# A change to a kernel

A Trainium2 kernel in raw Bass. Each change is traced through the code before it is run; then its result is given, and at the end why.

## The inputs

From the reference program:

~~~python
D_MODEL = 1024
BATCH = 1
SEQ = 256
DEPTH = 4
N_MIXERS = 3
N_FOX_LAYERS = (DEPTH + 2) // 3
N_HGRN_LAYERS = (DEPTH + 1) // 3
N_CONV_LAYERS = DEPTH // 3
FOX_HEADS = 16
FOX_HEAD_DIM = D_MODEL // FOX_HEADS
FOX_BLOCK = 128
FOX_IN_WIDTH = 3 * D_MODEL + FOX_HEADS
FORGET_BIAS_INIT = 1.0
HGRN_EXPAND = 128
HGRN_HEADS = D_MODEL // HGRN_EXPAND
HGRN_KEY_DIM = HGRN_EXPAND
HGRN_VAL_DIM = D_MODEL // HGRN_HEADS
HGRN_KEY_WIDTH = HGRN_HEADS * HGRN_KEY_DIM
HGRN_VAL_WIDTH = HGRN_HEADS * HGRN_VAL_DIM
HGRN_IN_WIDTH = 2 * HGRN_KEY_WIDTH + 2 * HGRN_VAL_WIDTH
HGRN_CHUNK = 64
CONV_WIDTH = 3
N_GROUPS = 4
EXPERTS_PER_GROUP = 8
N_EXPERTS = N_GROUPS * EXPERTS_PER_GROUP
TOP_K = 2
EXPERT_DIM = 256
DEEPNORM_ALPHA = (2 * DEPTH) ** 0.25
DEEPNORM_BETA = (8 * DEPTH) ** -0.25
LN_EPS = 1e-5
RMS_EPS = 1e-6
kernel_name = 'hybrid_fox_hgrn2_shortconv_hmoe_deepnorm'
_drawn_inputs = setup_inputs
def setup_inputs(seed: int = 0) -> dict:
    key = jax.random.key(seed)
    ks = jax.random.split(key, 22)
    d = D_MODEL
    return {
        'x': _normal(ks[0], (BATCH, SEQ, d), 1.0),
        'ln_mix_g': 1.0 + _normal(ks[1], (DEPTH, d), 0.02),
        'ln_mix_b': _normal(ks[2], (DEPTH, d), 0.02),
        'ln_ffn_g': 1.0 + _normal(ks[3], (DEPTH, d), 0.02),
        'ln_ffn_b': _normal(ks[4], (DEPTH, d), 0.02),
        'fox_w_in': _normal(ks[5], (N_FOX_LAYERS, d, FOX_IN_WIDTH), d ** -0.5),
        'fox_b_f': FORGET_BIAS_INIT + _normal(ks[6], (N_FOX_LAYERS, FOX_HEADS), 0.1),
        'fox_w_out': _normal(ks[7], (N_FOX_LAYERS, d, d), d ** -0.5 * DEEPNORM_BETA),
        'hgrn_w_in': _normal(ks[8], (N_HGRN_LAYERS, d, HGRN_IN_WIDTH), d ** -0.5),
        'hgrn_lb_logits': _normal(ks[9], (DEPTH, HGRN_KEY_WIDTH), 0.1),
        'hgrn_norm_g': 1.0 + _normal(ks[10], (N_HGRN_LAYERS, HGRN_VAL_DIM), 0.02),
        'hgrn_w_out': _normal(ks[11], (N_HGRN_LAYERS, HGRN_VAL_WIDTH, d), HGRN_VAL_WIDTH ** -0.5 * DEEPNORM_BETA),
        'conv_w_in': _normal(ks[12], (N_CONV_LAYERS, d, 3 * d), d ** -0.5),
        'conv_w': _normal(ks[13], (N_CONV_LAYERS, CONV_WIDTH, d), CONV_WIDTH ** -0.5),
        'conv_w_out': _normal(ks[14], (N_CONV_LAYERS, d, d), d ** -0.5 * DEEPNORM_BETA),
        'moe_w_group': _normal(ks[15], (DEPTH, d, N_GROUPS), d ** -0.5),
        'moe_b_group': _normal(ks[16], (DEPTH, N_GROUPS), 0.01),
        'moe_w_expert': _normal(ks[17], (DEPTH, d, N_EXPERTS), d ** -0.5),
        'moe_b_expert': _normal(ks[18], (DEPTH, N_EXPERTS), 0.01),
        'moe_w_gate': _normal(ks[19], (DEPTH, N_EXPERTS, d, EXPERT_DIM), d ** -0.5),
        'moe_w_up': _normal(ks[20], (DEPTH, N_EXPERTS, d, EXPERT_DIM), d ** -0.5),
        'moe_w_down': _normal(ks[21], (DEPTH, N_EXPERTS, EXPERT_DIM, d), EXPERT_DIM ** -0.5 * DEEPNORM_BETA),
    }
def setup_inputs(seed=0):
    import zlib
    import numpy as np
    out = dict(_drawn_inputs(seed))
    spreads = {}
    factors = {'fox_b_f': 3.877,
     'hgrn_lb_logits': 6.402,
     'hgrn_norm_g': 7.12,
     'moe_b_group': 8.0,
     'moe_b_expert': 8.0}
    for name, (base, spread) in spreads.items():
        noise = np.random.default_rng([zlib.crc32(name.encode()), seed]).standard_normal(out[name].shape)
        drawn = base * np.exp(spread * noise) if base else spread * noise
        out[name] = __import__('jax').numpy.asarray(drawn.astype(out[name].dtype))
    for name, factor in factors.items():
        out[name] = (out[name] * factor).astype(out[name].dtype)
    return out
~~~

## The kernel

This version passes the check below. Parts that the changes do not touch are left out, as marked.

~~~python
import math
from contextlib import ExitStack
import numpy as np
import concourse.bass as bass
from concourse import mybir
F32 = mybir.dt.float32
I32 = mybir.dt.int32
ACT = mybir.ActivationFunctionType
ALU = mybir.AluOpType
AX = mybir.AxisListType.X
P = 128
D = 1024
KD = D // P
T = 256
TC = T // P
DEPTH = 4
HEADS, HD = 16, 64
HH, HK = 8, 128
CW = 3
NG, EG = 4, 8
NE = NG * EG
ED = 256
FC = ED // P
HB = 512
NH = D // HB
# ... lines 26 to 28 left out
QE = 4
W = P // QE
NQ = NE // QE
NW = T // W
GU = 4
QU = GU + FC
# ... lines 35 to 40 stand in the diff
KINDS = [layer % 3 for layer in range(DEPTH)]
# ... lines 42 to 48 stand in the diff
def constants():
    i, j = np.arange(P)[:, None], np.arange(P)[None, :]
    parts = {
# ... lines 52 to 68 left out
    at, n = {}, 0
    for name, a in parts.items():
        at[name] = (n, n + a.shape[1])
# ... lines 72 to 77 stand in the diff
        self.of = {"A": 0, "V": 0}
        self.user, self.before = {}, {}
    def add(self, key, bank, drainer):
        self.no[key] = len(self.no) + 1
        self.bank[key], self.drainer[key] = bank, drainer
        self.of[drainer] += 1
        self.count[key] = self.of[drainer]
        self.before[key] = self.user.get(bank)
        self.user[bank] = key
    def mark(self, name, banks):
        self.before[name] = [self.user[b] for b in banks if b in self.user]
def plan():
    f = Fills()
    turn = [0]
    def rot(n, base=0):
        turn[0] += 1
        return base + turn[0] % n
    def transposed_x(j):
        for c in range(TC):
            for half in range(2):
                f.add(("xT", j, c, half), rot(4), "V" if (c, half) == (1, 1) else "A")
    transposed_x(-1)
# ... lines 100 to 120 stand in the diff
                f.add(("omlb", l, h), rot(8), "A")
            for h in range(NH):
                for c in range(TC):
# ... lines 124 to 161 left out
FILLS = plan()
def build(nc, a, out):
    with ExitStack() as ctx:
        def sb(name, shape, dt=F32):
            return ctx.enter_context(nc.sbuf_tensor(name, shape, dt))
        def sem(name):
            return ctx.enter_context(nc.semaphore(name))
        ring = sb("ring", [P, RING, UNIT])
        x = sb("x", [P, TC, D])
# ... lines 171 to 178 stand in the diff
        taps = sb("taps", [P, CW, KD])
        most = sb("most", [P, DEPTH], I32)
        psum = ctx.enter_context(nc.psum_tensor("psum", [P, 8, HB], F32))
        def table(name):
            return const[:, CONST_AT[name][0]:CONST_AT[name][1]]
        ident, ones, tri, strict = (table(n) for n in ("ident", "ones", "tri", "strict"))
# ... lines 185 to 187 left out
        def region(t, at, shape):
            n = int(np.prod(shape))
            v = t[:, at:at + n]
            if len(shape) == 1:
                return v
            names = "abcd"[:len(shape)]
            spec = f"p ({' '.join(names)}) -> p {' '.join(names)}"
            return v.rearrange(spec, **{k: s for k, s in zip(names[:-1], shape[:-1])})
        qa = region(work, 0, [HEADS, T])
# ... lines 197 to 214 stand in the diff
        i_sb = region(work, 6144, [TC, D])
        sg_sb = region(work, 8192, [TC, D])
        lbs = region(work, 10240, [2, D])
        lb_diag = region(work, 6144, [2, KD, P])
        qk = region(extra, 0, [2, TC, NL, P])
        masked = region(extra, 4096, [NL, P])
        scT = region(extra, 5120, [2, 3, P])
        square = region(extra, 5888, [TC, P])
        norm_g = region(small, 384, [HK])
        ssq = region(small, 336, [TC, HH])
# ... lines 225 to 234 stand in the diff
        silu_g = region(work, 3072, [ED])
        h_sb = region(work, 3328, [ED])
        hT = region(work, 3584, [FC + TC, P])
# ... lines 238 to 261 left out
        cmax = region(small, 236, [1])
        lb_in_sb = region(small, 240, [DEPTH, KD])
        lb_e = region(small, 272, [DEPTH, KD])
# ... lines 265 to 279 stand in the diff
        drained_by = {"A": sem("drained_act"), "V": sem("drained_dve")}
        x_ready, z_ready = sem("x_ready"), sem("z_ready")
        var_ready, seed_ready = sem("var_ready"), sem("seed_ready")
        ones_set = sem("ones_set")
        dve_step, act_step = sem("dve_step"), sem("act_step")
        lfz_ready, lfe_ready, lf_ready = sem("lfz_ready"), sem("lfe_ready"), sem("lf_ready")
        nmax_ready, p_ready = sem("nmax_ready"), sem("p_ready")
        fg_ready, log_ready = sem("fg_ready"), sem("log_ready")
        lbx_ready, lbe_ready, diag_ready = sem("lbx_ready"), sem("lbe_ready"), sem("diag_ready")
# ... lines 289 to 291 left out
        pad_set, y_conv = sem("pad_set"), sem("y_conv")
        dge_ready, ege_ready, picked_ready, most_ready = (sem(n) for n in ("dge_ready", "ege_ready", "picked_ready", "most_ready"))
        MOE = ("sel_ready", "gathered", "xw_ready", "silu_ready", "h_ready", "hT_filled", "hT_ready",
               "y_filled", "y0_ready", "y1_ready", "sel_made")
        first = {n: sem(f"{n}_1") for n in MOE}
        more = {n: sem(f"{n}_n") for n in MOE + ("combined", "shifted")}
        first["unit_used"], more["unit_used"] = unit_used, sem("unit_used_n")
        more_in = [sem(f"more_in{s}") for s in range(RING)]
# ... lines 300 to 302 left out
        def filled(key):
            return bank_filled, FILLS.no[key]
        def drained(key):
            return drained_by[FILLS.drainer[key]], FILLS.count[key]
        def bank(key, n=HB, at=0):
            return psum[:, FILLS.bank[key], at:at + n]
        def landed(n):
# ... lines 310 to 319 stand in the diff
                        return (out_half0, l + 1) if m == IN_UNITS[kind] else (z_ready, TC * (2 * l + 1))
                    name = {0: "qqkkvv", 1: "ffqqiigg", 2: "bbcchh"}[kind][m]
                    if name in "vig" or (kind == 1 and name == "f"):
# ... lines 323 to 332 left out
        def _(sp):
            w_in = {0: a["fox_w_in"], 1: a["hgrn_w_in"], 2: a["conv_w_in"]}
            w_out = {0: a["fox_w_out"], 1: a["hgrn_w_out"], 2: a["conv_w_out"]}
            def mixer(l):
                kind, j = KINDS[l], KINDS[:l].count(KINDS[l])
                for m in range(MIX_UNITS[kind]):
                    n = MIX_BASE[l] + m
                    if m < IN_UNITS[kind]:
                        col = (HGRN_ORDER[m] if kind == 1 else m) * HB
                        src = w_in[kind][j].rearrange("(p k) c -> p k c", k=KD)[:, :, col:col + HB]
                    else:
                        col = (m - IN_UNITS[kind]) * HB
                        src = w_out[kind][j].rearrange("(k p) c -> p k c", p=P)[:, :, col:col + HB]
                    dst = slot(n).rearrange("p (k c) -> p k c", k=KD)
                    if n >= RING:
                        sp.wait_ge(*used(n - RING))
# ... lines 349 to 384 stand in the diff
                experts(l)
                runs = more_path(sp, l, runs, experts_more)
                sp.wait_ge(more["unit_used"], runs * (MORE * QU) + FREE)
            for c in range(TC):
                sp.wait_ge(x_ready, TC * (2 * DEPTH - 1) + c + 1)
                sp.dma_start(out[0, c * P:(c + 1) * P, :], x[:, c, :]).then_inc(out_written, 16)
# ... lines 391 to 403 stand in the diff
                    pool.wait_ge(x_ready, TC * j)
                for g, name in enumerate(names):
                    pool.dma_start(affine[:, g, :], a[name][l].partition_broadcast(P)).then_inc(affine_in, 16)
# ... lines 407 to 417 stand in the diff
                pool.dma_start(w_router[:, :, 0:NG], a["moe_w_group"][l].rearrange("(p k) c -> p k c", k=KD)).then_inc(w_r_in, 16)
# ... lines 419 to 424 stand in the diff
                    pool.dma_start(qa[65:66, :, :], cum[0:HEADS, 0:1, :]).then_inc(cum_in, 16)
                    pool.dma_start(ka[64:65, :, :], cum[0:HEADS, 1:2, :]).then_inc(cum_in, 16)
                elif kind == 1:
                    for h in range(HH):
                        pool.wait_ge(*drained(("E", l, h, TC - 1, 1)))
# ... lines 430 to 439 left out
        def _(pe):
# ... lines 441 to 465 left out
            def weights_unit(l, n, name, m0):
                pe.wait_ge(*landed(n))
                w = slot(n).rearrange("p (k c) -> p k c", k=KD)
                for m in range(2):
                    key = (name, l, m0 + m)
                    free(key)
                    for s in range(2):
                        at = (2 * m + s) * P
                        for k in range(KD):
                            last = nc.tensor.matmul(bank(key, T, s * T), w[:, k, at:at + P], xT[:, k, :],
                                                    start=(k == 0), stop=(k == KD - 1))
                    last.then_inc(bank_filled, 1)
# ... lines 478 to 492 left out
            def output_projection(l, lhs):
                for h in range(NH):
# ... lines 495 to 497 left out
                    for c in range(TC):
                        for k in range(KD):
                            last = nc.tensor.matmul(psum[:, 4 + NH * c + h, :], lhs[:, k, c * P:(c + 1) * P], w[:, k, :],
# ... lines 501 to 503 left out
                    if h == 0:
                        last.then_inc(out_half0, 1)
            def o_transposes(l, ready):
                for c in range(TC):
                    pe.wait_ge(*ready(c))
                    for half in range(2):
                        transposes(("oT", l, c, half),
# ... lines 511 to 516 stand in the diff
                for c in range(TC):
                    for k in range(KD):
                        last = nc.tensor.matmul(bank(key, HEADS, c * HEADS), xT[:, k, c * P:(c + 1) * P], wf[:, k, :],
# ... lines 520 to 531 stand in the diff
                                 start=False, stop=True).then_inc(bank_filled, 1)
                for m in range(2):
                    tokens_unit(l, base + 4 + m, "v", m)
                pe.wait_ge(*drained(("q", l, 3)))
# ... lines 536 to 558 stand in the diff
                        pair = slice((g // 2) * P, (g // 2 + 1) * P)
                        nc.tensor.matmul(bank(key, P), pT[:, g % 2, 0:P], v_sb[:, 0, pair], start=True, stop=True)
                        nc.tensor.matmul(bank(key, P, P), pT[:, g % 2, P:T], v_sb[:, 0, pair], start=True, stop=False)
                        nc.tensor.matmul(bank(key, P, P), pT[:, g % 2, T:3 * P], v_sb[:, 1, pair],
                                         start=False, stop=True).then_inc(bank_filled, 1)
                o_transposes(l, lambda c: drained(("O", l, HEADS - 1)))
# ... lines 565 to 652 left out
            def gather(sems, n, par, half):
                pe.wait_ge(sems["sel_ready"], n + 1)
                pe.wait_ge(sems["xw_ready"], n * 2 + (half + FREE))
                for i in range(4):
                    for c in range(TC):
                        xk = x[:, c, :].rearrange("p (m k) -> p k m", k=KD)[:, 4 * half + i, :]
# ... lines 659 to 671 stand in the diff
                            rows = slice(W * e, W * (e + 1))
                            last = nc.tensor.matmul(psum[rows, 0, :].rearrange("p (t f) -> p t f", t=2),
                                                    xw[:, par, k, rows], w[:, e, kk],
                                                    start=(k == 0), stop=(k == KD - 1))
                    last.then_inc(sems["unit_used"], 1)
                if ahead:
                    gather(sems, n + 1, 1 - par, 0)
# ... lines 679 to 682 left out
                for c in range(TC):
                    last = nc.tensor.transpose(psum[:, 3, (FC + c) * P:(FC + c + 1) * P], selg[:, par, c, :], ident)
                last.then_inc(sems["hT_filled"], 1)
                if ahead:
                    gather(sems, n + 1, 1 - par, 1)
# ... lines 688 to 696 stand in the diff
                            last = nc.tensor.matmul(psum[rows, 2 + h, :], hT[:, j, rows], w[:, e, h * HB:(h + 1) * HB],
                                                    start=(j == 0), stop=(j == FC - 1))
                        if h == 0 and j == FC - 1:
                            last.then_inc(sems["y_filled"], 1)
                    last.then_inc(sems["unit_used"], 1)
                pe.wait_ge(sems["y0_ready"], n + (1 + FREE))
                pe.wait_ge(sems["y1_ready"], n + (1 + FREE))
                for c in range(TC):
                    for h in range(NH):
                        last = nc.tensor.matmul(psum[:, 4 + NH * c + h, :], hT[:, FC + c, :], y_sb[:, h * HB:(h + 1) * HB],
                                                start=False, stop=last_quad, skip_group_check=True)
                    if last_quad and sems is first:
                        last.then_inc(z_ready, 1)
# ... lines 710 to 734 stand in the diff
                wait_xT(2 * l - 1)
                if KINDS[l] == 0:
                    attention(l, KINDS[:l].count(0))
# ... lines 738 to 759 left out
                nc.tensor.matmul(bank(key, NE, 2 * NE), ones, picked[:, 1, :], start=False, stop=True).then_inc(bank_filled, 1)
                free(("moe banks", l))
                experts(l)
                runs = more_path(pe, l, runs, experts_more)
                if l < DEPTH - 1:
# ... lines 765 to 772 stand in the diff
                ins.then_inc(act_step, 1)
                act.wait_ge(act_step, steps[0])
            def drain(key, dst, src, func=ACT.Copy, **kw):
                act.wait_ge(*filled(key))
                nc.scalar.activation(dst, src, func, **kw).then_inc(drained_by["A"], 1)
# ... lines 778 to 795 left out
            def attention(l, j):
# ... lines 797 to 799 left out
                nc.scalar.activation(lf_t, lf_t, ACT.Ln, bias=1.0).then_inc(lfe_ready, 1)
                for m in range(4):
                    key = ("q", l, m)
                    act.wait_ge(*filled(key))
                    for s in range(2):
                        ins = nc.scalar.activation(qa[0:HD, 4 * m + s:4 * m + s + 3:2, :],
                                                   psum[HD * s:HD * (s + 1), FILLS.bank[key], :].rearrange("p (m t) -> p m t", m=2),
                                                   ACT.Copy, scale=HD ** -0.5)
                    ins.then_inc(drained_by["A"], 1)
# ... lines 809 to 824 stand in the diff
                    for s, name in enumerate(("lb", "omlb")):
                        drain((name, l, h), lbs[:, s, h * HB:(h + 1) * HB], bank((name, l, h)))
                for h in range(NH):
                    for c in range(TC):
                        drain(("fg", l, h, c), fg[:, c, h * HB:(h + 1) * HB], bank(("fg", l, h, c)), ACT.Sigmoid)
                for m in range(4):
                    drain(("q", l, m), qT[:, 2 * m:2 * m + 2, :], bank(("q", l, m)).rearrange("p (m t) -> p m t", m=2))
# ... lines 832 to 842 left out
                for h in range(HH + 2):
# ... lines 844 to 851 left out
                    if h >= 2:
                        g = h - 2
                        act.wait_ge(*filled(("pv", l, g)))
                        act.wait_ge(ssq_ready, g)
                        for c in range(TC):
                            ins = nc.scalar.activation(square[:, c, :], bank(("pv", l, g), P, c * P), ACT.Square,
                                                       accum_out=ssq[:, c, g:g + 1])
                        ins.then_inc(ssq_ready, 1)
# ... lines 860 to 866 stand in the diff
                act.wait_ge(sems["gathered"], n * 2 + half + 1)
                nc.scalar.activation(xw[:, par, 4 * half:4 * half + 4, :], psum[:, 1, :].rearrange("p (k s) -> p k s", k=4),
                                     ACT.Copy).then_inc(sems["xw_ready"], 1)
            def quad(sems, n, par, ahead):
                act.wait_ge(sems["unit_used"], n * QU + (GU + spare(sems)))
                nc.scalar.activation(silu_g, psum[:, 0, 0:ED], ACT.Silu).then_inc(sems["silu_ready"], 1)
                if ahead:
                    tokens(sems, n + 1, 1 - par, 0)
                    tokens(sems, n + 1, 1 - par, 1)
                act.wait_ge(sems["unit_used"], n * QU + (QU + spare(sems)))
                nc.scalar.activation(y_sb[:, HB:D], psum[:, 3, :], ACT.Copy).then_inc(sems["y1_ready"], 1)
# ... lines 878 to 885 left out
            def experts_more(l, runs):
                with act.Fori(0, NW - 1) as w:
                    with act.Fori(0, NQ) as q:
                        n = runs * MORE + w * NQ + q
                        tokens(more, n, 0, 0)
                        tokens(more, n, 0, 1)
                        quad(more, n, 0, False)
            for sems in (first, more):
                act.sem_inc(sems["xw_ready"], FREE)
                act.sem_inc(sems["y1_ready"], FREE)
            act.wait_ge(lbx_ready, 1)
            nc.scalar.activation(lb_e, lb_e, ACT.Exp).then_inc(lbe_ready, 1)
            x_drains(-1)
            runs = 0
            for l in range(DEPTH):
                if KINDS[l] == 0:
                    attention(l, KINDS[:l].count(0))
                elif KINDS[l] == 1:
# ... lines 904 to 916 left out
        def _(dve):
# ... lines 918 to 928 left out
                v.tensor_copy(xT[:, 4:8, P:T], bank(key).rearrange("p (k t) -> p k t", k=4)).then_inc(drained_by["V"], 1)
# ... lines 930 to 957 left out
            def attention(l, j):
# ... lines 959 to 968 left out
                for m in range(4):
                    key = ("k", l, m)
                    dve.wait_ge(*filled(key))
                    for s in range(2):
                        ins = v.tensor_copy(ka[0:HD, 4 * m + s:4 * m + s + 3:2, :],
                                            psum[HD * s:HD * (s + 1), FILLS.bank[key], :].rearrange("p (m t) -> p m t", m=2))
                    ins.then_inc(drained_by["V"], 1)
                key = ("cum", l)
                dve.wait_ge(*filled(key))
# ... lines 978 to 996 stand in the diff
                        dve.wait_ge(*filled(key))
                        for c in range(TC):
                            ins = v.tensor_scalar(o_sb[:, c, g * HD:(g + 1) * HD], bank(key, HD, c * P + (g % 2) * HD),
                                                  rsum[:, g % 2, c:c + 1], None, ALU.mult)
                        ins.then_inc(drained_by["V"], 1)
                o_drains(l)
            def lower_bounds():
                l = KINDS.index(1)
                dve.wait_ge(lb_in, 16)
                step(v.tensor_reduce(lb_m, lb_in_sb.rearrange("p r k -> p k r"), AX, ALU.max))
                v.tensor_tensor(lb_e, lb_in_sb, lb_m.unsqueeze(1).to_broadcast([P, DEPTH, KD]),
                                ALU.subtract).then_inc(lbx_ready, 1)
                dve.wait_ge(lbe_ready, 1)
                step(v.tensor_reduce(lb_s, lb_e.rearrange("p r k -> p k r"), AX, ALU.add))
                step(v.reciprocal(lb_s, lb_s))
                step(v.tensor_reduce(lb_m, lb_e[:, 1:l + 1, :].rearrange("p r k -> p k r"), AX, ALU.add))
                step(v.tensor_tensor(lb_v[:, 0, :], lb_m, lb_s, ALU.mult))
                step(v.tensor_scalar(lb_v[:, 1, :], lb_v[:, 0, :], -1.0, 1.0, ALU.mult, ALU.add))
# ... lines 1015 to 1071 left out
            def convolution(l):
                dve.wait_ge(taps_in, 16 * CW)
                dve.wait_ge(pad_set, 1)
                for m in range(4):
                    key = ("h", l, m)
# ... lines 1077 to 1083 stand in the diff
                        for k in (2 * m, 2 * m + 1):
                            z, tap = zT[:, k, w:w + T], taps[:, w, k:k + 1]
                            if w == 0:
                                ins = v.tensor_scalar(yT[:, k, :], z, tap, None, ALU.mult)
                            else:
                                ins = v.scalar_tensor_tensor(out=yT[:, k, :], in0=z, scalar=tap, in1=yT[:, k, :],
# ... lines 1090 to 1150 left out
            def quad(sems, n, ahead):
                if ahead:
                    ahead()
                dve.wait_ge(sems["silu_ready"], n + 1)
                v.tensor_tensor(h_sb, silu_g, psum[:, 0, ED:2 * ED], ALU.mult).then_inc(sems["h_ready"], 1)
                dve.wait_ge(sems["hT_filled"], n + (1 + FREE))
                v.tensor_copy(hT, psum[:, 3, :].rearrange("p (i s) -> p i s", i=FC + TC)).then_inc(sems["hT_ready"], 1)
                dve.wait_ge(sems["y_filled"], n + 1)
                v.tensor_copy(y_sb[:, 0:HB], psum[:, 2, :]).then_inc(sems["y0_ready"], 1)
# ... lines 1160 to 1169 left out
            def experts_more(l, runs):
                dve.wait_ge(z_ready, TC * (2 * l + 2))
                with dve.Fori(0, NW - 1) as w:
                    v.tensor_scalar(rank, rank, float(-W), None, ALU.add).then_inc(more["shifted"], 1)
                    with dve.Fori(0, NQ) as q:
                        n = runs * MORE + w * NQ + q
                        dve.wait_ge(more["shifted"], runs * (NW - 1) + w + 1)
                        dve.wait_ge(more["combined"], n + FREE)
                        select(more, n, q * QE, 0)
                        quad(more, n, None)
            for sems in (first, more):
                dve.sem_inc(sems["h_ready"], FREE)
                dve.sem_inc(sems["y0_ready"], FREE)
            lower_bounds()
            x_drains(-1)
            runs = 0
            for l in range(DEPTH):
                if KINDS[l] == 0:
                    attention(l, KINDS[:l].count(0))
                elif KINDS[l] == 1:
# ... lines 1190 to 1215 left out
~~~

## The check

Each version is built for the chip and then run in the instruction-level simulator with its race detector on. The run must end, and the outputs must be finite and agree with the reference within bounds. A version can fail by a data race, a semaphore race, a deadlock, NaN or inf, wrong values, a read of memory that it has not written, or a refusal by the build. The simulator fills memory that was never written with NaN and refuses most reads of bytes that still belong to an earlier tile.

## Change 1, to the kernel above

~~~diff
--- before.py
+++ after.py
@@ -35,6 +35,7 @@
 UNIT = 4096
 RING = 6
 assert QU % RING == 0
+EARLY = 3
 WINDOW_LIMIT = W
 MORE = (NW - 1) * NQ
 FREE = 1
@@ -42,7 +43,7 @@
 IN_UNITS = {0: 6, 1: 8, 2: 6}
 HGRN_ORDER = [2, 3, 0, 1, 4, 5, 6, 7]
 MIX_UNITS = {k: n + NH for k, n in IN_UNITS.items()}
-MIX_BASE = [sum(MIX_UNITS[k] for k in KINDS[:l]) + NQ * QU * l for l in range(DEPTH)]
+MIX_BASE = [sum(MIX_UNITS[k] for k in KINDS[:l]) + (NQ * QU - EARLY) * l for l in range(DEPTH)]
 MOE_BASE = [MIX_BASE[l] + MIX_UNITS[KINDS[l]] for l in range(DEPTH)]
 LEVELS = [64, 32, 16, 8, 4, 2, 1]
 NL = len(LEVELS) + 1
@@ -72,6 +73,7 @@
         n += a.shape[1]
     return np.concatenate([np.asarray(a, np.float32) for a in parts.values()], 1), at
 CONST, CONST_AT = constants()
+EARLY_AT = 6160
 class Fills:
     def __init__(self):
         self.no, self.bank, self.drainer, self.count = {}, {}, {}, {}
@@ -100,21 +102,22 @@
     for l in range(DEPTH):
         kind = KINDS[l]
         if kind == 0:
-            f.add(("f", l), rot(8), "V")
             for name, drainer in (("q", "A"), ("k", "V")):
                 for m in range(4):
                     f.add((name, l, m), rot(8), drainer)
+                if name == "q":
+                    f.add(("f", l), rot(8), "V")
             f.add(("cum", l), rot(8), "V")
             for h in range(NH):
                 for c in range(TC):
                     f.add(("v", l, h, c), rot(8), "A")
-            for h in range(HEADS + 2):
+            for h in range(HEADS + 3):
                 if h < HEADS:
                     f.add(("S", l, h), rot(8), "V")
-                if 1 <= h <= HEADS:
-                    f.add(("PT", l, h - 1), rot(8), "A")
-                if h >= 2:
-                    f.add(("O", l, h - 2), rot(8), "V")
+                if 2 <= h < HEADS + 2:
+                    f.add(("PT", l, h - 2), rot(8), "A")
+                if h >= 3:
+                    f.add(("O", l, h - 3), rot(8), "V")
         elif kind == 1:
             for h in range(NH):
                 f.add(("lb", l, h), rot(8), "A")
@@ -171,8 +174,8 @@
         xT = sb("xT", [P, KD, T])
         affine = sb("affine", [P, 2, D])
         const = sb("const", [P, CONST.shape[1]])
-        work = sb("work", [P, 12288])
-        extra = sb("extra", [P, 6144])
+        work = sb("work", [P, EARLY_AT + EARLY * UNIT])
+        extra = work[:, 12288:]
         small = sb("small", [P, 512])
         w_router = sb("w_router", [P, KD, NG + NE])
         b_router = sb("b_router", [P, DEPTH, NG + NE])
@@ -197,18 +200,17 @@
         ka = region(work, 4096, [HEADS, T])
         v_sb = region(work, 8192, [TC, D])
         o_sb = region(work, 10240, [TC, D])
-        sm = region(extra, 0, [2, 384])
-        pexp = region(extra, 768, [2, 384])
-        pT = region(extra, 1536, [2, 384])
-        cum = region(extra, 2304, [2, T])
-        lf = region(extra, 2816, [TC, HEADS])
-        lf_t = region(extra, 2848, [TC, HEADS])
-        lf_z = region(extra, 2880, [TC, HEADS])
-        wf = region(extra, 3072, [KD, HEADS])
-        bf = region(extra, 3200, [HEADS])
-        nmax = region(extra, 2944, [2, TC])
-        psums = region(extra, 3216, [HEADS, TC])
-        rsum = region(extra, 2952, [2, TC])
+        cum = region(work, 10240, [2, T])
+        lf = region(work, 10752, [TC, HEADS])
+        lf_t = region(work, 10784, [TC, HEADS])
+        lf_z = region(work, 10816, [TC, HEADS])
+        wf = region(work, 5504, [KD, HEADS])
+        bf = region(work, 5632, [HEADS])
+        sm = region(extra, 0, [3, 384])
+        pT = region(extra, 1152, [2, 384])
+        psums = region(extra, 1920, [HEADS, TC])
+        nmax = region(extra, 1952, [3, TC])
+        rsum = region(extra, 1958, [2, TC])
         qT = region(work, 0, [HH, T])
         kT = region(work, 2048, [HH, T])
         fg = region(work, 4096, [TC, D])
@@ -225,10 +227,9 @@
         ssq_t = region(small, 352, [TC, HH])
         rms = region(small, 368, [TC, HH])
         bT = region(work, 0, [KD, T])
-        cT = region(work, 2048, [KD, T])
-        yT = region(work, 4096, [KD, T])
         PADT = T + CW - 1
-        zT = region(work, 6144, [KD, PADT])
+        zT = region(work, 2048, [KD, PADT])
+        yT = region(work, 2048 + KD * PADT, [KD, T])
         xw = region(work, 0, [2, KD, P])
         sel = region(work, 2048, [2, TC, P])
         selg = region(work, 2560, [2, TC, P])
@@ -265,15 +266,16 @@
         lb_m = region(small, 304, [KD])
         lb_s = region(small, 312, [KD])
         lb_v = region(small, 320, [2, KD])
-        picked = region(extra, 0, [TC, NE])
-        gates = region(extra, 64, [TC, NE])
-        rank = region(extra, 128, [TC, NE])
-        a1 = region(extra, 192, [TC, NE])
-        a2 = region(extra, 256, [TC, NE])
-        le = region(extra, 320, [TC, NE])
+        picked = region(work, 5120, [TC, NE])
+        gates = region(work, 5184, [TC, NE])
+        rank = region(work, 5248, [TC, NE])
+        a1 = region(work, 5312, [TC, NE])
+        a2 = region(work, 5376, [TC, NE])
+        le = region(work, 5440, [TC, NE])
         const_in, x_in, b_in, w_r_in, wf_in, taps_in, lb_in, cum_in, norm_in = (
             sem(n) for n in ("const_in", "x_in", "b_in", "w_r_in", "wf_in", "taps_in", "lb_in", "cum_in", "norm_in"))
-        affine_in = sem("affine_in")
+        affine_in, tables_in = sem("affine_in"), sem("tables_in")
+        early_in = [sem(f"early_in{s}") for s in range(EARLY)]
         unit_in = [sem(f"unit_in{s}") for s in range(RING)]
         unit_used, out_half0 = sem("unit_used"), sem("out_half0")
         bank_filled = sem("bank_filled")
@@ -310,10 +312,12 @@
             return unit_in[n % RING], 32 * (n // RING + 1)
         def slot(n):
             return ring[:, n % RING, :]
+        def early_slot(u):
+            return region(work, EARLY_AT + u * UNIT, [UNIT])
         def used(n):
             for l in range(DEPTH):
-                if MOE_BASE[l] <= n < MOE_BASE[l] + NQ * QU:
-                    return unit_used, NQ * QU * l + n - MOE_BASE[l] + 1
+                if MOE_BASE[l] <= n < MOE_BASE[l] + NQ * QU - EARLY:
+                    return unit_used, NQ * QU * l + n - MOE_BASE[l] + EARLY + 1
                 if MIX_BASE[l] <= n < MOE_BASE[l]:
                     m, kind = n - MIX_BASE[l], KINDS[l]
                     if m >= IN_UNITS[kind]:
@@ -349,36 +353,53 @@
                     for g in range(2):
                         sp.dma_start(dst[:, 4 * g:4 * g + 4, :],
                                      src[:, 4 * g:4 * g + 4, :]).then_inc(unit_in[n % RING], 16)
-            def quad_unit(l, e0, u, s, into):
+            def quad_unit(l, e0, u, to, into):
                 if u < GU:
-                    dst = ring[:, s, :].rearrange("p (t e k) -> p t e k", t=2, e=QE)
+                    dst = to.rearrange("p (t e k) -> p t e k", t=2, e=QE)
                     step = KD // GU * ED
                     for t, w in enumerate((a["moe_w_gate"], a["moe_w_up"])):
                         src = w[l, bass.ds(e0, QE)].rearrange("e (p k) f -> p e (k f)", p=P)
                         sp.dma_start(dst[:, t], src[:, :, u * step:(u + 1) * step]).then_inc(into, 16)
                 else:
-                    dst = ring[:, s, :].rearrange("p (e c) -> p e c", e=QE)
+                    dst = to.rearrange("p (e c) -> p e c", e=QE)
                     for g in range(2):
                         src = a["moe_w_down"][l, bass.ds(e0 + 2 * g, 2)].rearrange("e (j p) c -> p j e c", p=P)
                         sp.dma_start(dst[:, 2 * g:2 * g + 2], src[:, u - GU]).then_inc(into, 16)
+            def early_unit(l, u):
+                if KINDS[l] == 1:
+                    sp.wait_ge(*filled(("oT", l, TC - 1, 1)))
+                elif KINDS[l] == 0 and u < 2:
+                    sp.wait_ge(*filled(("O", l, HEADS - 1) if u == 0 else ("oT", l, TC - 1, 1)))
+                quad_unit(l, 0, u, early_slot(u), early_in[u])
             def experts(l):
-                for u in range(QU):
-                    n = MOE_BASE[l] + u
+                of = [(v + EARLY) % QU for v in range(QU)]
+                early_unit(l, EARLY - 1)
+                for v in range(QU):
+                    n = MOE_BASE[l] + v
+                    if v == QU - NH:
+                        for u in range(EARLY - 1):
+                            early_unit(l, u)
                     sp.wait_ge(*used(n - RING))
-                    quad_unit(l, 0, u, n % RING, unit_in[n % RING])
-                with sp.Fori(1, NQ) as q:
-                    for u in range(QU):
-                        s = (MOE_BASE[l] + u) % RING
-                        sp.wait_ge(unit_used, q * QU + (NQ * QU * l + u + 1 - RING))
-                        quad_unit(l, q * QE, u, s, unit_in[s])
+                    quad_unit(l, 0 if of[v] >= EARLY else QE, of[v], slot(n), unit_in[n % RING])
+                def turn(q, units):
+                    for v in units:
+                        s = (MOE_BASE[l] + v) % RING
+                        sp.wait_ge(unit_used, q * QU + (NQ * QU * l + v + EARLY + 1 - RING))
+                        quad_unit(l, q * QE if of[v] >= EARLY else q * QE + QE, of[v], ring[:, s, :], unit_in[s])
+                with sp.Fori(1, NQ - 1) as q:
+                    turn(q, range(QU))
+                turn(NQ - 1, range(QU - EARLY))
             def experts_more(l, runs):
                 sp.wait_ge(unit_used, NQ * QU * (l + 1))
                 with sp.Fori(0, NW - 1) as w:
                     with sp.Fori(0, NQ) as q:
                         sp.wait_ge(more["unit_used"], runs * (MORE * QU) + w * (NQ * QU) + q * QU + FREE)
                         for u in range(QU):
-                            s = (MOE_BASE[l] + u) % RING
-                            quad_unit(l, q * QE, u, s, more_in[s])
+                            s = (MOE_BASE[l] - EARLY + u) % RING
+                            quad_unit(l, q * QE, u, ring[:, s, :], more_in[s])
+            sp.dma_start(x[:], a["x"][0].rearrange("(c p) d -> p c d", p=P)).then_inc(x_in, 16)
+            tables = CONST_AT["ident"][0]
+            sp.dma_start(const[:, tables:], a["const"][:, tables:]).then_inc(const_in, 16)
             runs = 0
             for l in range(DEPTH):
                 mixer(l)
@@ -391,13 +412,14 @@
             sp.wait_ge(out_written, 16 * TC)
         @block.gpsimd
         def _(pool):
-            pool.dma_start(lb_in_sb, a["hgrn_lb_logits"].rearrange("r (p k) -> p r k", k=KD)).then_inc(lb_in, 16)
-            pool.dma_start(b_router[:, :, 0:NG], a["moe_b_group"].partition_broadcast(P)).then_inc(b_in, 16)
-            pool.dma_start(b_router[:, :, NG:], a["moe_b_expert"].partition_broadcast(P)).then_inc(b_in, 16)
-            pool.dma_start(norm_g, a["hgrn_norm_g"][0].partition_broadcast(P)).then_inc(norm_in, 16)
-            for w in range(CW):
-                pool.dma_start(taps[:, w, :], a["conv_w"][0, w].rearrange("(k p) -> p k", p=P),
-                               allow_slow_non_contiguous=True).then_inc(taps_in, 16)
+            def small_loads():
+                pool.dma_start(lb_in_sb, a["hgrn_lb_logits"].rearrange("r (p k) -> p r k", k=KD)).then_inc(lb_in, 16)
+                pool.dma_start(b_router[:, :, 0:NG], a["moe_b_group"].partition_broadcast(P)).then_inc(b_in, 16)
+                pool.dma_start(b_router[:, :, NG:], a["moe_b_expert"].partition_broadcast(P)).then_inc(b_in, 16)
+                pool.dma_start(norm_g, a["hgrn_norm_g"][0].partition_broadcast(P)).then_inc(norm_in, 16)
+                for w in range(CW):
+                    pool.dma_start(taps[:, w, :], a["conv_w"][0, w].rearrange("(k p) -> p k", p=P),
+                                   allow_slow_non_contiguous=True).then_inc(taps_in, 16)
             def load_affine(j):
                 l, names = j // 2, (("ln_mix_g", "ln_mix_b"), ("ln_ffn_g", "ln_ffn_b"))[j % 2]
                 if j:
@@ -407,11 +429,10 @@
             for l in range(DEPTH):
                 kind, j = KINDS[l], KINDS[:l].count(KINDS[l])
                 if kind == 0:
-                    if j:
-                        pool.wait_ge(*filled(("f", l - 3)))
-                        pool.wait_ge(drained_by["V"], FILLS.count[("f", l - 3)])
                     pool.dma_start(wf, a["fox_w_in"][j].rearrange("(p k) c -> p k c", k=KD)[:, :, 3 * D:]).then_inc(wf_in, 16)
                     pool.dma_start(bf, a["fox_b_f"][j].partition_broadcast(P)).then_inc(wf_in, 16)
+                if l == 0:
+                    small_loads()
                 load_affine(2 * l)
                 if l:
                     pool.wait_ge(*filled(("logits", l - 1)))
@@ -419,6 +440,7 @@
                 pool.dma_start(w_router[:, :, NG:], a["moe_w_expert"][l].rearrange("(p k) c -> p k c", k=KD)).then_inc(w_r_in, 16)
                 if kind == 0:
                     nc.gpsimd.memset(qa[64:66, :, :], 1.0).then_inc(ones_set, 1)
+                    pool.wait_ge(*drained(("f", l)))
                     nc.gpsimd.memset(ka[64:66, :, :], 1.0).then_inc(ones_set, 1)
                     pool.wait_ge(ones_set, 2 * (j + 1))
                     pool.wait_ge(*drained(("cum", l)))
@@ -511,6 +533,8 @@
                                    [o_sb[:, c, (4 * half + i) * P:(4 * half + i + 1) * P] for i in range(4)])
             def attention(l, j):
                 base = MIX_BASE[l]
+                for m in range(2):
+                    weights_unit(l, base + m, "q", 2 * m)
                 key = ("f", l)
                 free(key)
                 pe.wait_ge(wf_in, 32 * (j + 1))
@@ -520,12 +544,11 @@
                                                 start=(k == 0), stop=(k == KD - 1))
                 last.then_inc(bank_filled, 1)
                 for m in range(2):
-                    weights_unit(l, base + m, "q", 2 * m)
-                for m in range(2):
                     weights_unit(l, base + 2 + m, "k", 2 * m)
                 key = ("cum", l)
                 free(key)
                 pe.wait_ge(lf_ready, j + 1)
+                pe.wait_ge(tables_in, 16)
                 nc.tensor.matmul(psum[0:HEADS, FILLS.bank[key], 0:T], lf[:, 0, :],
                                  const[:, CONST_AT["tri"][0]:CONST_AT["ones"][1]], start=True, stop=False)
                 nc.tensor.matmul(psum[0:HEADS, FILLS.bank[key], P:T], lf[:, 1, :], tri,
@@ -536,23 +559,23 @@
                 pe.wait_ge(*drained(("k", l, 3)))
                 pe.wait_ge(*drained(("v", l, 1, 1)))
                 pe.wait_ge(cum_in, 32 * (j + 1))
-                for h in range(HEADS + 2):
+                for h in range(HEADS + 3):
                     if h < HEADS:
                         key = ("S", l, h)
                         free(key)
                         nc.tensor.matmul(bank(key, P), qa[0:66, h, 0:P], ka[0:66, h, 0:P], start=True, stop=True)
                         nc.tensor.matmul(bank(key, T, P), qa[0:66, h, P:T], ka[0:66, h, :],
                                          start=True, stop=True).then_inc(bank_filled, 1)
-                    if 1 <= h <= HEADS:
-                        g = h - 1
+                    if 2 <= h < HEADS + 2:
+                        g = h - 2
                         key = ("PT", l, g)
                         free(key)
                         pe.wait_ge(p_ready, j * HEADS + g + 1)
                         for i in range(3):
-                            last = nc.tensor.transpose(bank(key, P, i * P), pexp[:, g % 2, i * P:(i + 1) * P], ident)
+                            last = nc.tensor.transpose(bank(key, P, i * P), sm[:, g % 3, i * P:(i + 1) * P], ident)
                         last.then_inc(bank_filled, 1)
-                    if h >= 2:
-                        g = h - 2
+                    if h >= 3:
+                        g = h - 3
                         key = ("O", l, g)
                         free(key)
                         pe.wait_ge(*drained(("PT", l, g)))
@@ -659,13 +682,12 @@
                         last = nc.tensor.matmul(psum[:, 1, i * P:(i + 1) * P], xk, sel[:, par, c, :],
                                                 start=(c == 0), stop=(c == TC - 1))
                 last.then_inc(sems["gathered"], 1)
-            def quad(sems, n, par, unit0, ready, ahead, last_quad):
+            def quad(sems, n, par, slots, ahead, last_quad):
                 pe.wait_ge(sems["xw_ready"], n * 2 + (2 + FREE))
                 pe.wait_ge(sems["h_ready"], n + FREE)
                 for u in range(GU):
-                    s = (unit0 + u) % RING
-                    pe.wait_ge(*ready(s))
-                    w = ring[:, s, :].rearrange("p (t e k f) -> p e k t f", t=2, e=QE, f=ED)
+                    pe.wait_ge(*slots[u][1])
+                    w = slots[u][0].rearrange("p (t e k f) -> p e k t f", t=2, e=QE, f=ED)
                     for kk in range(KD // GU):
                         k = u * (KD // GU) + kk
                         for e in range(QE):
@@ -688,9 +710,8 @@
                 pe.wait_ge(sems["hT_ready"], n + 1)
                 pe.wait_ge(sems["y0_ready"], n + FREE)
                 for j in range(FC):
-                    s = (unit0 + GU + j) % RING
-                    pe.wait_ge(*ready(s))
-                    w = ring[:, s, :].rearrange("p (e c) -> p e c", e=QE)
+                    pe.wait_ge(*slots[GU + j][1])
+                    w = slots[GU + j][0].rearrange("p (e c) -> p e c", e=QE)
                     for h in range(NH):
                         for e in range(QE):
                             rows = slice(W * e, W * (e + 1))
@@ -710,25 +731,26 @@
                 if sems is more:
                     last.then_inc(more["combined"], 1)
             def experts(l):
-                fills = [MOE_BASE[l] // RING + ((MOE_BASE[l] + u) % RING < MOE_BASE[l] % RING) for u in range(QU)]
-                of_slot = {(MOE_BASE[l] + u) % RING: fills[u] for u in range(QU)}
+                unit0 = MOE_BASE[l] - EARLY
+                def in_ring(at, i=None):
+                    return [(slot(at + u), landed(at + u) if i is None else (landed(at + u)[0], i * 64 + landed(at + u)[1]))
+                            for u in range(QU)]
                 gather(first, l * NQ, 0, 0)
                 gather(first, l * NQ, 0, 1)
+                early = [(early_slot(u), (early_in[u], 32 * (l + 1))) for u in range(EARLY)]
+                quad(first, l * NQ, 0, early + in_ring(unit0)[EARLY:], True, False)
                 with pe.Fori(0, NQ // 2 - 1) as i:
-                    for par in range(2):
-                        quad(first, i * 2 + (l * NQ + par), par, MOE_BASE[l],
-                             lambda s: (unit_in[s], i * 64 + 32 * (of_slot[s] + par + 1)), True, False)
-                for par in range(2):
-                    q = NQ - 2 + par
-                    quad(first, l * NQ + q, par, MOE_BASE[l],
-                         lambda s: (unit_in[s], 32 * (of_slot[s] + q + 1)), par == 0, par == 1)
+                    for p in range(2):
+                        quad(first, i * 2 + (l * NQ + 1 + p), 1 - p, in_ring(unit0 + (1 + p) * QU, i), True, False)
+                quad(first, l * NQ + NQ - 1, 1, in_ring(unit0 + (NQ - 1) * QU), False, True)
             def experts_more(l, runs):
                 with pe.Fori(0, NW - 1) as w:
                     with pe.Fori(0, NQ) as q:
                         n = runs * MORE + w * NQ + q
                         gather(more, n, 0, 0)
                         gather(more, n, 0, 1)
-                        quad(more, n, 0, MOE_BASE[l], lambda s: (more_in[s], n * 32 + 32), False, True)
+                        at = [(MOE_BASE[l] - EARLY + u) % RING for u in range(QU)]
+                        quad(more, n, 0, [(ring[:, s, :], (more_in[s], n * 32 + 32)) for s in at], False, True)
             x_transposes(-1)
             runs = 0
             for l in range(DEPTH):
@@ -765,8 +787,9 @@
                     x_transposes(2 * l + 1)
         @block.scalar
         def _(act):
-            act.dma_start(x[:], a["x"][0].rearrange("(c p) d -> p c d", p=P)).then_inc(x_in, 16)
-            act.dma_start(const[:], a["const"]).then_inc(const_in, 16)
+            act.wait_ge(*landed(0))
+            tables = CONST_AT["ident"][0]
+            act.dma_start(const[:, 0:tables], a["const"][:, 0:tables]).then_inc(tables_in, 16)
             steps = [0]
             def step(ins):
                 steps[0] += 1
@@ -809,16 +832,17 @@
                 for h in range(NH):
                     for c in range(TC):
                         drain(("v", l, h, c), v_sb[:, c, h * HB:(h + 1) * HB], bank(("v", l, h, c)))
-                for h in range(HEADS + 1):
+                for h in range(HEADS + 2):
+                    if h >= 2:
+                        drain(("PT", l, h - 2), pT[:, h % 2, :], bank(("PT", l, h - 2), 3 * P))
                     if h < HEADS:
                         act.wait_ge(nmax_ready, j * HEADS + h + 1)
                         for c in range(TC):
                             cols = slice(0, P) if c == 0 else slice(P, 3 * P)
-                            ins = nc.scalar.activation(pexp[:, h % 2, cols], sm[:, h % 2, cols], ACT.Exp, scale=-1.0,
-                                                       bias=nmax[:, h % 2, c:c + 1], accum_out=psums[:, h, c:c + 1])
+                            e = sm[:, h % 3, cols]
+                            ins = nc.scalar.activation(e, e, ACT.Exp, scale=-1.0,
+                                                       bias=nmax[:, h % 3, c:c + 1], accum_out=psums[:, h, c:c + 1])
                         ins.then_inc(p_ready, 1)
-                    if h >= 1:
-                        drain(("PT", l, h - 1), pT[:, (h - 1) % 2, :], bank(("PT", l, h - 1), 3 * P))
                 o_drains(l)
             def hgrn(l):
                 for h in range(NH):
@@ -860,7 +884,8 @@
                 inverse_roots(ssq, ssq_t, rms, ssqe_ready, 1, rms_seed)
                 o_drains(l)
             def convolution(l):
-                for name, to in (("b", bT), ("c", cT)):
+                act.wait_ge(pad_set, 1)
+                for name, to in (("b", bT), ("c", zT[:, :, CW - 1:PADT])):
                     for m in range(4):
                         drain((name, l, m), to[:, 2 * m:2 * m + 2, :], bank((name, l, m)).rearrange("p (m t) -> p m t", m=2))
             def tokens(sems, n, par, half):
@@ -978,19 +1003,19 @@
                 c16 = psum[0:HEADS, FILLS.bank[key], 0:T]
                 v.tensor_copy(cum[0:HEADS, 0, :], c16)
                 v.tensor_scalar(cum[0:HEADS, 1, :], c16, -1.0, None, ALU.mult).then_inc(drained_by["V"], 1)
-                for h in range(HEADS + 2):
+                for h in range(HEADS + 3):
                     if h < HEADS:
                         key = ("S", l, h)
                         dve.wait_ge(*filled(key))
-                        if h >= 2:
-                            dve.wait_ge(p_ready, j * HEADS + h - 1)
-                        s = sm[:, h % 2, :]
+                        if h >= 3:
+                            dve.wait_ge(*filled(("PT", l, h - 3)))
+                        s = sm[:, h % 3, :]
                         v.tensor_tensor(s, causal, bank(key, 3 * P), ALU.subtract).then_inc(drained_by["V"], 1)
                         dve.wait_ge(*drained(key))
-                        v.tensor_reduce(nmax[:, h % 2, 0:1], s[:, 0:P], AX, ALU.min)
-                        v.tensor_reduce(nmax[:, h % 2, 1:2], s[:, P:3 * P], AX, ALU.min).then_inc(nmax_ready, 1)
-                    if h >= 2:
-                        g = h - 2
+                        v.tensor_reduce(nmax[:, h % 3, 0:1], s[:, 0:P], AX, ALU.min)
+                        v.tensor_reduce(nmax[:, h % 3, 1:2], s[:, P:3 * P], AX, ALU.min).then_inc(nmax_ready, 1)
+                    if h >= 3:
+                        g = h - 3
                         key = ("O", l, g)
                         dve.wait_ge(p_ready, j * HEADS + g + 1)
                         step(v.reciprocal(rsum[:, g % 2, :], psums[:, g, :]))
@@ -1077,7 +1102,8 @@
                     two = slice(2 * m, 2 * m + 2)
                     dve.wait_ge(*drained(("c", l, m)))
                     dve.wait_ge(*filled(key))
-                    v.tensor_tensor(zT[:, two, CW - 1:PADT], bank(key).rearrange("p (m t) -> p m t", m=2), cT[:, two, :],
+                    v.tensor_tensor(zT[:, two, CW - 1:PADT], bank(key).rearrange("p (m t) -> p m t", m=2),
+                                    zT[:, two, CW - 1:PADT],
                                     ALU.mult).then_inc(drained_by["V"], 1)
                     dve.wait_ge(*drained(key))
                     for w in range(CW):
~~~

### Trace

1. The hunks in order.
- `EARLY = 3`: `MIX_BASE` drops three ring units per layer, and `EARLY_AT = 6160`.
- `plan`: `f` follows `q`; `PT` and `O` run one head later.
- `work` becomes 6160 + 3*4096 = 18448 columns and `extra` is its tail from 12288.
- Attention scratch moves: `cum`, `lf*` to 10240 and up, `wf`/`bf` to 5504, `sm` three deep with `pexp` gone.
- Convolution: `cT` is dropped, `zT` and `yT` move. Router tables go to 5120..5504.
- Semaphores `tables_in` and `early_in` are new; `used` counts shift by `EARLY`.
- SP: `early_unit`, new `experts` order, the x load and part of the constants.
- Pool: small loads are later, the `wf` wait is gone, the `ka` memset waits on `f`.
- PE: `f` after `q`, a `tables_in` wait, slots passed as lists.
- ACT: table load after `landed(0)`, in-place Exp, convolution `c` into `zT`. DVE: matching order changes.

2. Ring numbering. Does the stream still match? SP issues v = 0..5 with `of` = 3,4,5,0,1,2, the last three for quad 1. The loop covers q = 1..6, then `turn(7, range(3))` covers units 3..5 of quad 7. That is 6 + 36 + 3 = 45 = `NQ * QU - EARLY`. Ring unit 6q+v must await the use of 6q+v-6, which is count 48l + 6q + v - 6 + 4. The code gives `q * QU + (48l + v + 3 + 1 - 6)`, the same.

3. PE side. Quad 0 takes three early slots and `in_ring(unit0)[3:]`. The loop has i = 0,1,2 and p = 0,1, so quads 1..6 with parities 1,0,1,0,1,0; quad 7 has parity 1. Twelve units per i are two fills per slot, hence 64 in the semaphore. At i = 1, p = 0 the units are `unit0 + 18 + u`, matching `landed(unit0 + 6 + u)` plus 64. `early_in[u]` gains 32 per layer and is awaited at 32(l+1). The more path uses one slot formula on both sides. These agree.

4. Bank order. Can `f` after `q` deadlock, as ACT needs `lfz_ready` before draining `q`? Turns 1..4 give xT banks 1,2,3,0; `q` gets 5,6,7,0 and `f` gets bank 1, last held by xT. Five successive turns modulo 8 never coincide, so `f` never needs a `q` drain. `k` 3 returns to the bank of `q` 0, by when `f` is filled and ACT can move. No cycle.

5. Softmax pipeline. At h = 3 DVE overwrites `sm[:, 0]` after `filled(("PT", l, 0))`, hence after PE read head 0 and after ACT's Exp. `nmax[:, 0]` closes by the same wait. ACT writes `pT[:, g % 2]` after PT g is filled; PE issues `O` g-2 before PT g, and the Trainium skill states that matmuls complete in program order. That reuse closes.

6. Scratch in `ka`. `wf` is 5504..5632 and `bf` 5632..5648, inside `ka` 4096..8192. DVE's `k` copies wait for fills that PE issues after `f`, and Pool's `ka` memset waits `drained(("f", l))`. The exact DVE lines for `f` are left out. For l = 3 the `wf` load could touch the conv's `yT` 4112..6160; the call that loads the second affine pair of layer 2 is in left-out lines, so its order is not shown.

7. Constants. The PE waits `tables_in` at 16 before reading `tri`; DVE's `causal` read follows an `S` fill issued after that wait. The complete order of `parts` is left out. ACT's `landed(0)` needs only SP's first unit, which has no use wait.

8. Convolution. `zT` is 2048..4112 (8*258 = 2064) and `yT` ends at 4112 + 2048 = 6160, exactly `EARLY_AT`. ACT waits `pad_set` before writing `zT`; DVE multiplies in place after `drained(("c", l, m))`. No early slot overlaps these.

9. Early slot extents. Slot 0 is 6160..10256, slot 1 is 10256..14352, slot 2 is 14352..18448. Attention's tail is `extra` + 1962 = 14250, below slot 2, so u = 2 without a wait is clear of attention. In HGRN every early unit waits for the last oT fill, after its inputs have been consumed.

10. Attention with u = 0. Which buffers lie in 6160..10256? `ka` to 8192, `v_sb` 8192..10240, and then 10240..10256. `o_sb = region(work, 10240, [TC, D])` begins at 10240, so its first 16 columns, `o_sb[:, 0, 0:16]` of head 0, belong to slot 0 as well. Is their last read awaited? The line is `sp.wait_ge(*filled(("O", l, HEADS - 1) if u == 0 else ("oT", l, TC - 1, 1)))`. For u = 0 that is the fill of O for head 15. PE then enters `o_transposes(l, lambda c: drained(("O", l, HEADS - 1)))` and its first transpose (c = 0, half = 0) reads `o_sb[:, 0, 0:P]`, including those 16 columns.

11. Does another SP wait close it? `early_unit(l, 0)` runs at v = 4, before that unit's own `used` wait. The newest preceding one is v = 3, for mixer unit MOE_BASE - 3, m = 5, the second `v` weight unit, read before the heads begin. The oT wait belongs to u = 1 and comes after the u = 0 DMAs are issued. Nothing orders the DMA against the transpose.

12. Is the tail really written? `dst` is `[p, t=2, e=4, k=512]`, 4096 columns; the `t = 1` DMA from `moe_w_up` ends at 10256 and so covers 10240..10256 on all partitions. PE's transpose needs a DVE drain after the same O fill, so the two are concurrent. This holds in layer 0 and again in layer 3. Depending on timing, head 0's output would also be replaced by weights.

13. Space: `work` plus `extra` grow by 16 columns, 64 bytes per partition; the total cannot be formed because the constant width is left out. The forecast is a data race on `o_sb[:, 0, 0:16]` in layer 0, present on every schedule since no wait separates the accesses. Wrong values would be its consequence, ranked behind it. The items resting on left-out lines show no fault.

Verdict before the run: it fails with a data race (chance of passing: 4 in 100).

### Result

The version failed with a data race.

~~~text
RaceCondition: Single-core race (core 0)
READ(work) without proper synchronization with prior op WRITE(work) that updates early_in0 to 32, but this READ only waited on early_in0 >= 0. The prior op is SDMA packets on HWDGE queue of SP (qSPDynamicHW) engines 0,1,2,3,4,5,6,7,8,9,10,11,12,13,14,15 (#29 on engine 0).
Prior Instruction I-88 :  SP DMACopy out=[dt.float32@work_set+8208:[[18448, 128], [512, 4], [1, 512]]] in=[dt.float32@in_moe_w_up_set:[[2048, 128], [262144, 4], [1, 512]]] queue=qSPDynamicHW mode=Copy oob_is_err=True cce_op=AluOpType.bypass single_packet=False ant_dge_precooked=True  update:S[early_in0]+=16
Current Instruction I-1561 :  PE Matmult wait:S[drained_dve]>=35 out=[dt.float32@psum_set+1536:[[4096, 128], [1, 128]]] in=[dt.float32@const_set+2856:[[2984, 128], [1, 128]], dt.float32@work_set+10240:[[18448, 128], [1, 128]]] start_tensor_calc=True stop_tensor_calc=True is_transpose=True tile_size=(128, 128) tile_position=(0, 0) 
~~~

## Trying a fix

Steps 10 to 12 found this fault. I-88 is the `t = 1` DMA of early slot 0, writing `work` columns 8208 to 10255; I-1561 is the first transpose, reading 10240 to 10367 in `o_sb`. Its printed wait is for `drained_dve` 35, and SP waited merely for the fill of O, head 15.

~~~diff
--- before.py
+++ after.py
@@ -370,5 +370,5 @@
                     sp.wait_ge(*filled(("oT", l, TC - 1, 1)))
                 elif KINDS[l] == 0 and u < 2:
-                    sp.wait_ge(*filled(("O", l, HEADS - 1) if u == 0 else ("oT", l, TC - 1, 1)))
+                    sp.wait_ge(*filled(("oT", l, 0, 0) if u == 0 else ("oT", l, TC - 1, 1)))
                 quad_unit(l, 0, u, early_slot(u), early_in[u])
             def experts(l):
~~~

The fill of `("oT", l, 0, 0)` follows the only transposes that read the sixteen shared columns; the next block starts at 10368. It also follows every read of `ka` and `v_sb`. No deadlock is added: these transposes need no later expert unit, and slot 1 already waits for a later fill. Space and counts stay unchanged. The remaining risk is a second fault in layers 1 to 3 that this early stop hid, especially in scratch used by left-out lines. Chance of passing: 86 in 100.

The patched version passed the check.

The pass confirms that waiting for the fill of `("oT", l, 0, 0)` orders slot 0's DMAs after the read; the patched version was not run on a chip. The patch cures the fault, in layers 0 and 3 alike, since both use that line. It gives up part of the overlap: slot 0 can no longer load beside head 15's drain and the first transposes. Slot 1 keeps its wait; in attention slot 2 has no such wait before or after the patch, as it lies clear of the attention buffers.

## Why change 1 failed

A DMA may overwrite bytes that a compute engine reads only after a wait or an explicit drain, placed before it on the issuing queue, that covers the last of those reads. A fill of an earlier key on the same engine does not cover a later read. The Trainium skill ("Architecture — The Big Picture") says engines synchronise only through semaphores. Before the change the expert units went only into `ring`, a buffer apart from `work`, so no expert weight could land in `o_sb`.

A chip can be harmed: no semaphore separates the DMA from the transpose. Whether the weights land first depends on timing; this was not run on a chip.

The trace in hindsight. The forecast was right. Steps 10 to 12 decided it, and they hold: slot 0 ends at 10256, `o_sb` starts at 10240, and the `u == 0` wait names the O fill, not the oT fill. Step 6, on `wf` against `yT`, and step 7, on the order of `parts`, rested on left-out lines. The result of the failing version does not settle them, but the patched version passes with `wf` still at 5504 and the split table load in place. The layer 3 recurrence in step 12 follows from the code; the failing run stopped in layer 0 and never showed it.

To carry over. When a DMA prefetch slot is laid over live scratch, compute each slot's end column against the start of every buffer beside it, and check that the waits before its DMA cover the last access to the bytes the slot shares with each buffer, even for an overlap of a few columns.
